# A change to a kernel

A Trainium2 kernel in Tile. Each change is traced through the code before it is run; then its result is given, and at the end why.

## The inputs

From the reference program:

~~~python
D_MODEL = 1024
BATCH = 1
SEQ = 512
DEPTH = 2
N_A_LAYERS = DEPTH // 2
N_B_LAYERS = DEPTH - N_A_LAYERS
DN_ALPHA = (2 * DEPTH) ** 0.25
DN_BETA = (8 * DEPTH) ** -0.25
SSD_EXPAND = 2
SSD_D_INNER = SSD_EXPAND * D_MODEL
SSD_HEAD_DIM = 64
SSD_N_HEADS = SSD_D_INNER // SSD_HEAD_DIM
SSD_N_GROUPS = 8
SSD_HEADS_PER_GROUP = SSD_N_HEADS // SSD_N_GROUPS
SSD_D_STATE = 128
SSD_CONV = 4
SSD_CHUNK = 128
SSD_GN = SSD_N_GROUPS * SSD_D_STATE
SSD_CONV_DIM = SSD_D_INNER + 2 * SSD_GN
SSD_IN_DIM = 2 * SSD_D_INNER + 2 * SSD_GN + SSD_N_HEADS
SSD_DT_MIN = 0.001
SSD_DT_MAX = 0.1
MLA_N_HEADS = D_MODEL // 128
MLA_Q_RANK = 384
MLA_KV_RANK = 256
MLA_NOPE = 128
MLA_ROPE = 64
MLA_V = 128
ROPE_THETA = 10000.0
Q_BLOCK = 128
MAX_POS_OFFSET = 1024
FFN_HIDDEN = 2816
FFN_CONV = 3
LN_EPS = 1e-5
RMS_EPS = 1e-6
kernel_name = 'yoco_ssd_mla_convffn_deepnorm'
~~~

The reference program's inputs, by name, type and shape:

~~~text
x: float32 [1, 512, 1024]
positions: int32 [1, 512]
ssd_in_proj: float32 [1, 1024, 6176]
ssd_conv_w: float32 [1, 4, 4096]
ssd_conv_b: float32 [1, 4096]
ssd_dt_bias: float32 [1, 32]
ssd_A_log: float32 [1, 32]
ssd_D: float32 [1, 32]
ssd_norm_g: float32 [1, 2048]
ssd_out_proj: float32 [1, 2048, 1024]
kv_down_proj: float32 [1024, 320]
kv_norm_g: float32 [256]
kv_up_k: float32 [256, 1024]
kv_up_v: float32 [256, 1024]
q_down_proj: float32 [1, 1024, 384]
q_norm_g: float32 [1, 384]
q_up_proj: float32 [1, 384, 1536]
attn_out_proj: float32 [1, 1024, 1024]
ffn_up: float32 [2, 1024, 5632]
ffn_conv_w: float32 [2, 3, 5632]
ffn_conv_b: float32 [2, 5632]
ffn_down: float32 [2, 2816, 1024]
ln_mix_g: float32 [2, 1024]
ln_mix_b: float32 [2, 1024]
ln_ffn_g: float32 [2, 1024]
ln_ffn_b: float32 [2, 1024]
~~~

## The kernel

This version passes the check below. Parts that the changes do not touch are left out, as marked.

~~~python
from contextlib import ExitStack
import numpy as np
import concourse.bass as bass
import concourse.tile as tile
from concourse import mybir
from concourse.masks import make_identity
F32 = mybir.dt.float32
F32R = mybir.dt.float32r
BF16 = mybir.dt.bfloat16
I32 = mybir.dt.int32
AF = mybir.ActivationFunctionType
ALU = mybir.AluOpType
AX = mybir.AxisListType
PSUM = bass.MemoryType.PSUM
P = 128
SEQ = 512
NT = SEQ // P
DM = 1024
KT = DM // P
HID = 2816
HT = HID // P
ALPHA = 4.0 ** 0.25
LN_EPS = 1e-5
RMS_EPS = 1e-6
class WStream:
    def __init__(self, k, items, nb, nst, la):
        self.k, self.items, self.nb, self.nst, self.la = k, items, nb, nst, la
        self.loaded = 0
        self.split = 0
        self.done = 0
        self.st = {}
        self.w = {}
    def _load(self):
        i = self.loaded
        src, f = self.items[i]
        t = self.k.wst.tile([P, 1024], F32, name="wst")
        dst = t[:, :f]
        if len(src.shape) == 3:
            dst = dst.rearrange("p (a n) -> p a n", a=src.shape[1])
        self.k.nc.sync.dma_start(dst, src)
        self.st[i] = t
        self.loaded += 1
    def _split(self, nst=None):
# ... lines 44 to 49 left out
        h = self.k.wh.tile([P, 1024], F32R, name="wh")
        l = self.k.wl.tile([P, 1024], F32R, name="wl")
# ... lines 52 to 54 left out
        self.split += 1
        while self.loaded < min(len(self.items), self.split + (self.nst if nst is None else nst)):
            self._load()
    def ahead(self, i, la=None):
        lim = min(len(self.items), i + (self.la if la is None else la) + 1, self.done + self.nb)
        while self.split < lim:
            self._split()
    def get(self, i, la=None):
        self.ahead(i, la)
        assert self.split > i, (i, self.split, self.done)
        return self.w[i]
    def retire(self, i):
        assert i == self.done
        del self.w[i]
        self.done += 1
class K:
    def __init__(self, tc, ctx, nb=6, nst=3, la=4):
# ... lines 72 to 74 left out
        pool = lambda n, b, **kw: ctx.enter_context(tc.tile_pool(name=n, bufs=b, **kw))
# ... lines 76 to 84 left out
        self.warm = self.const.tile([P, P], F32, name="warm")
        nc.vector.memset(self.warm, 1.0)
        self.ident = self.const.tile([P, P], F32, name="ident")
        make_identity(nc, self.ident)
        self.mhalf = self.small.tile([P, 1], F32, name="mhalf")
        nc.gpsimd.memset(self.mhalf, -0.5)
        self.h = self.hp.tile([P, NT, DM], F32, name="h")
        self.pend = []
        self.st = {}
    def new_ht(self):
        self.htt = self.htp.tile([P, KT, 2, SEQ], F32R, name="ht")
        self.ht = [self.htt[:, k] for k in range(KT)]
        return self.ht
    def bank(self):
        return self.ps.tile([P, 512], F32, name="ps")
    def mm_a(self, out, w, xts, ts, c0=None, m=P, first=True, last=True):
        nc = self.nc
        wh, wl = w
        nk = len(xts)
        for p, (w, x) in enumerate(((wh, 0), (wl, 0), (wh, 1))):
            for k in range(nk):
                nc.tensor.matmul(out, w[:, k, :], xts[k][:, x, ts], start=first and p == 0 and k == 0,
                                 stop=last and p == 2 and k == nk - 1, skip_group_check=True)
    def mm_b(self, out, xt, tsl, wh, wl, start, stop):
        nc = self.nc
        nc.tensor.matmul(out, xt[:, 0, tsl], wh, start=start, stop=False, skip_group_check=True)
        nc.tensor.matmul(out, xt[:, 0, tsl], wl, start=False, stop=False, skip_group_check=True)
        nc.tensor.matmul(out, xt[:, 1, tsl], wh, start=False, stop=stop, skip_group_check=True)
    def load_ln(self, gb):
        nc = self.nc
        t = self.lnp.tile([P, 2, DM], F32, name="lngb")
        nc.sync.dma_start(t, gb.rearrange("(o a) d -> o a d", o=1).broadcast_to([P, 2, DM]))
        self.gb = t
    def add_mix(self, i, hf, ps, scale, last=False):
        hs = self.h[:, i, hf * 512:(hf + 1) * 512]
        kw = {}
        if last:
            if i not in self.st:
                self.st[i] = self.small.tile([P, 6], F32, name="lnst", bufs=4)
            kw["accum_out"] = self.st[i][:, hf:hf + 1]
        a, b = (hs, ps) if isinstance(scale, float) else (ps, hs)
        self.nc.vector.scalar_tensor_tensor(hs, a, scale, b, op0=ALU.mult, op1=ALU.add, **kw)
    def ln_apply(self, i):
# ... lines 128 to 132 left out
        junk = self.junk[0].tile([P, DM], BF16, name="lnjunk", tag=self.junk[1])
# ... lines 134 to 142 left out
    def ln_last(self, i, bs, out):
# ... lines 144 to 146 left out
        t = self.small.tile([P, 6], F32, name="lnlast")
        c, qa, qb, sb, nmu, sa = (t[:, j:j + 1] for j in range(6))
        d, q, v, e, rstd = (s[:, j:j + 1] for j in range(1, 6))
        junk = self.junk[0].tile([P, DM], BF16, name="lnjunk", tag=self.junk[1])
# ... lines 151 to 169 left out
    def transpose_h(self, i):
        nc = self.nc
        ts = slice(i * P, (i + 1) * P)
        for q in range(2):
            b = self.bank()
            for j in range(4):
                k = q * 4 + j
                nc.tensor.transpose(b[:, j * P:(j + 1) * P], self.h[:, i, k * P:(k + 1) * P], self.ident)
            bv = b.rearrange("p (k t) -> p k t", k=4)
            hi = self.htt[:, q * 4:(q + 1) * 4, 0, ts]
            nc.scalar.copy(hi, bv)
            nc.vector.tensor_tensor(self.htt[:, q * 4:(q + 1) * 4, 1, ts], bv, hi, op=ALU.subtract)
    def flush(self):
        for f in self.pend:
            f()
        self.pend = []
# ... lines 186 to 198 left out
def conv3_silu_gate(k, pools, bg, bv, cw, c, gt):
# ... lines 200 to 202 left out
    for b, ch in ((bg, c), (bv, c + HT)):
        a = fw.tile([P, SEQ], F32, name="acc")
# ... lines 205 to 213 left out
def ffn(k, ws, base, cwp, gb, la=2, out=None, mid=None):
    nc, tc = k.nc, k.tc
    with ExitStack() as c:
        pool = lambda n, b: c.enter_context(tc.tile_pool(name=n, bufs=b))
        pools = {"fw": pool("fw", 4), "gt": pool("gt", 12), "cw": pool("cw", 1)}
        k.junk = (pools["fw"], "acc")
        cw = pools["cw"].tile([P, 2 * HT, 4], F32, name="cw")
        nc.sync.dma_start(cw, cwp)
        k.load_ln(gb)
        n = base
        for r in range(2):
            gts = []
            def finish(ci, bg, bv):
                gt = pools["gt"].tile([P, 2, SEQ], F32R, name="gt")
                conv3_silu_gate(k, pools, bg, bv, cw, ci, gt)
                gts.append(gt)
            c0 = r * 11
            if k.pend:
                bs = [k.bank() for _ in range(4)]
                wv = lambda i, la=None: [x.rearrange("p (k m) -> p k m", k=KT) for x in ws.get(n + i, la)]
                for i in range(4):
                    if i == 3:
                        k.flush()
                    k.mm_a(bs[i][:, :256], wv(i, 3 - i), k.ht, slice(0, 256))
                for i in range(4):
                    k.mm_a(bs[i][:, 256:], wv(i), k.ht, slice(256, 512))
                    ws.retire(n + i)
                    if i % 2:
                        ws.ahead(n + i + 1)
                        finish(c0 + i // 2, bs[i - 1], bs[i])
                n += 4
                c0 += 2
            for ci in range(c0, r * 11 + 11):
                bg, bv = k.bank(), k.bank()
                ws.ahead(n + 1)
                for b, i in ((bg, n), (bv, n + 1)):
                    w = [x.rearrange("p (k m) -> p k m", k=KT) for x in ws.get(i)]
                    k.mm_a(b, w, k.ht, slice(0, 512))
                    ws.retire(i)
                n += 2
                ws.ahead(n)
                finish(ci, bg, bv)
            if mid and not r:
                mid()
            for hf in range(2):
                sl = slice(hf * 512, (hf + 1) * 512)
                final = r == 1 and hf == 1
                if not final:
                    bs = [k.bank() for _ in range(NT)]
                    for j in range(0, 11, 2):
                        m = min(2, 11 - j)
                        wh, wl = ws.get(n)
                        for jj in range(m):
                            for i in range(NT):
                                k.mm_b(bs[i], gts[j + jj], slice(i * P, (i + 1) * P), wh[:, jj * 512:(jj + 1) * 512],
                                       wl[:, jj * 512:(jj + 1) * 512], j + jj == 0, j + jj == 10)
                        ws.retire(n)
                        n += 1
                    ws.ahead(n)
                    for i in range(NT):
                        k.add_mix(i, hf, bs[i], ALPHA if r == 0 else 1.0, r == 1)
                else:
                    if out is None:
                        k.new_ht()
                    def piece(i, b, c0, c1, retire):
                        for jc in range(6):
                            wh, wl = ws.get(n + jc)
                            for jj in range(2 if jc < 5 else 1):
                                j = jc * 2 + jj
                                o = slice(jj * 512 + c0, jj * 512 + c1)
                                k.mm_b(b, gts[j], slice(i * P, (i + 1) * P), wh[:, o], wl[:, o], j == 0, j == 10)
                            if retire:
                                ws.retire(n + jc)
                    for i in range(NT):
                        if out is not None and i == NT - 1:
                            bs = [k.bank(), k.bank()]
                            for e in range(2):
                                piece(i, bs[e][:, :256], e * 256, e * 256 + 256, e == 1)
                            k.ln_last(i, [v[:, :256] for v in bs], out[i * P:(i + 1) * P, :])
                            continue
                        b = k.bank()
                        piece(i, b, 0, 512, i == NT - 1)
                        if i == NT - 1:
                            ws.ahead(n + 6, la)
                        k.add_mix(i, hf, b, 1.0, True)
                        if out is None and i:
                            k.transpose_h(i - 1)
                        k.ln_apply(i)
                        if out is not None:
                            for f in range(2):
                                fs = slice(f * 512, (f + 1) * 512)
                                nc.sync.dma_start(out[i * P:(i + 1) * P, fs], k.h[:, i, fs])
                    n += 6
    if out is None:
        k.pend = [lambda: k.transpose_h(NT - 1)]
    return n
NH, HD, NG, HPG, NS = 32, 64, 8, 4, 128
GC = HPG * HD
ZW = GC + NH
ZDT = ((0, 3), (3, 5), (5, 8))
XT = ((0, 1), (1, 2), (2, 3), (3, 5), (5, 7), (7, 8))
OUT_AT = {2: 0, 3: 1, 4: 2, 5: 3, 7: 4}
WARM = 9
LAG = [18, 13, 6, 10, 8, 13]
DRAM = bass.MemoryType.DRAM
def ssd_items(xbc, zdt, zw, ow):
    it = []
    for a, b in ZDT:
        it.append((zdt[:, a:b, :], (b - a) * ZW))
    for g in range(NG):
        for t in (16 + g, 24 + g, 2 * g, 2 * g + 1):
            it.append((xbc[t], 1024))
        it += [(zw[j], 1024) for j in (2 * g + 1, 2 * g + 2) if 2 < j + 1 <= 2 * NG]
        if g in OUT_AT:
            it += [(ow[r * P:(r + 1) * P, :], 1024) for r in (2 * OUT_AT[g], 2 * OUT_AT[g] + 1)]
    it += [(ow[r * P:(r + 1) * P, :], 1024) for r in range(2 * NG - 6, 2 * NG)]
    return it
def ssd(k, ws, base, xT, x, cwp, hv, ngp, gb):
    nc, tc = k.nc, k.tc
    with ExitStack() as cx:
        pool = lambda n, b, **kw: cx.enter_context(tc.tile_pool(name=n, bufs=b, **kw))
        one = pool("s1", 1)
        cvp = pool("cv", 8)
        thp = pool("th", 2)
        k.junk = (thp, "th")
        ytp = pool("yt", 7)
        par = pool("s0", 1)
        drp = pool("drp", 1, space=DRAM)
        cw = par.tile([P, 32, 5], F32, name="cw4")
        rstd = par.tile([P, NG, NT], F32, name="rstd")
        ng = par.tile([P, 2, 16], F32, name="ng")
        hb = par.tile([P, 2, NH], F32, name="hb")
        ht = k.new_ht()
        tri = one.tile([P, P], F32, name="tri")
        nc.gpsimd.memset(tri, 1.0)
        nc.gpsimd.affine_select(tri, tri, pattern=[[1, P]], compare_op=ALU.is_ge, fill=0.0, base=0, channel_multiplier=-1)
        ones = one.tile([P, P], F32, name="ones")
        nc.gpsimd.memset(ones, 1.0)
        xv = xT.rearrange("(k p) n -> p k n", p=P)
        warm = k.bank()
        for _ in range(WARM):
            nc.tensor.matmul(warm[:, :P], k.warm, k.warm, start=True, stop=True)
        xs = {}
        w0 = k.wst.tile([P, 1024], F32, name="wst")
        ws.loaded = 1
        for a, e in XT:
            st = ytp.tile([P, 1024], F32, name="xst", tag="yT")
            nc.sync.dma_start(st[:, :(e - a) * 512].rearrange("p (k n) -> p k n", k=e - a), xv[:, a:e, :])
            for j in range(a, e):
                xs[j] = st[:, (j - a) * 512:(j - a + 1) * 512]
            if a < 3:
                nc.sync.dma_start(w0[:, a * ZW:e * ZW].rearrange("p (k m) -> p k m", k=1), ws.items[0][0][:, a:e, :])
            elif e < KT:
                ws._load()
            else:
                nc.sync.dma_start(hb, hv.rearrange("(o a) d -> o a d", o=1).broadcast_to([P, 2, NH]))
        nc.sync.dma_start(cw, cwp)
        nc.sync.dma_start(ng, ngp)
        G = {}
        n = [base]
        def bulk():
            b = k.bank()
            w = [v.rearrange("p (k m) -> p k m", k=KT) for v in ws.get(n[0])]
            k.mm_a(b, w, ht, slice(0, SEQ))
            ws.retire(n[0])
            n[0] += 1
            ws.ahead(n[0])
            return b
        def a_tile(ch):
            b = bulk()
            t = cvp.tile([P, SEQ], F32, name="cv")
            nc.scalar.activation(t, b, AF.Identity, bias=cw[:, ch, 4:5], scale=cw[:, ch, 3:4])
            for d in range(1, 4):
                nc.vector.scalar_tensor_tensor(t[:, d:], b[:, :SEQ - d], cw[:, ch, 3 - d:4 - d], t[:, d:], op0=ALU.mult, op1=ALU.add)
            th = thp.tile([P, SEQ], F32, name="th")
            nc.scalar.activation(th, t, AF.Tanh)
            nc.vector.scalar_tensor_tensor(t, th, 1.0, t, op0=ALU.add, op1=ALU.mult)
            return t
        D = {}
        def dt_part1(bs):
            W = NT * NH
            sc = cvp.tile([P, SEQ], F32, name="cv")
            t0, t1, t2, t3 = (sc[:, i * W:(i + 1) * W] for i in range(4))
            dt = one.tile([P, NT, NH], F32, name="dt")
            dta = one.tile([P, NT, NH], F32, name="dta")
            dtf = dt.rearrange("p c h -> p (c h)")
            hbb = hb.unsqueeze(2)
            for c in range(NT):
                nc.vector.tensor_tensor(t0[:, c * NH:(c + 1) * NH], bs[c][:, GC:ZW], hb[:, 0], op=ALU.add)
            nc.vector.scalar_tensor_tensor(t1, t0, -1.0, t0, op0=ALU.mult, op1=ALU.min)
            nc.scalar.activation(t1, t1, AF.Exp)
            nc.scalar.activation(hb[:, 1], hb[:, 1], AF.Exp)
            nc.vector.tensor_scalar(t2, t1, 2.0, None, op0=ALU.add)
            nc.vector.reciprocal(t2, t2)
            nc.vector.tensor_tensor(t1, t1, t2, op=ALU.mult)
            nc.vector.tensor_tensor(t2, t1, t1, op=ALU.mult)
            nc.vector.tensor_scalar(t3, t2, 2.0 / 17.0, None, op0=ALU.mult)
            for m in (15, 13, 11, 9, 7, 5, 3):
                nc.vector.scalar_tensor_tensor(t3, t3, 2.0 / m, t2, op0=ALU.add, op1=ALU.mult)
            nc.vector.scalar_tensor_tensor(t3, t3, 2.0, t1, op0=ALU.add, op1=ALU.mult)
            nc.vector.scalar_tensor_tensor(dtf, t0, 0.0, t3, op0=ALU.max, op1=ALU.add)
            nc.vector.scalar_tensor_tensor(dta, dt, -1.0, hbb[:, 1].broadcast_to([P, NT, NH]), op0=ALU.mult, op1=ALU.mult)
            D.update(dt=dt, dta=dta)
        def dt_part2():
            dta = D["dta"]
            W = NT * NH
            dtaf = dta.rearrange("p c h -> p (c h)")
            b1, b2 = k.bank(), k.bank()
            for c in range(NT):
                nc.tensor.matmul(b2[:NH, c * P:(c + 1) * P], dta[:, c, :], tri, start=True, stop=True)
            nc.tensor.matmul(b1[:, :W], tri, dtaf, start=True, stop=True)
            nc.tensor.matmul(b1[:, W:2 * W], ones, dtaf, start=True, stop=True)
            cT = cvp.tile([P, SEQ], F32, name="cv")
            nc.scalar.copy(cT[:NH, :], b2[:NH, :])
            cumd = drp.tile([NH, SEQ], F32, name="cumd")
            nc.sync.dma_start(cumd, cT[:NH, :])
            cum = one.tile([P, NT, NH], F32, name="cum")
            ecl = one.tile([P, NT, NH], F32, name="ecl")
            wend = one.tile([P, NT, NH], F32, name="wend")
            fl = lambda t: t.rearrange("p c h -> p (c h)")
            nc.scalar.copy(fl(cum), b1[:, :W])
            nc.vector.tensor_tensor(fl(wend), b1[:, W:2 * W], fl(cum), op=ALU.subtract)
            nc.scalar.activation(fl(ecl), b1[:, W:2 * W], AF.Exp)
            nc.scalar.activation(fl(wend), fl(wend), AF.Exp)
            nc.vector.tensor_tensor(fl(wend), fl(wend), fl(D["dt"]), op=ALU.mult)
            D.update(cum=cum, ecl=ecl, wend=wend, cumd=cumd)
        def bc(t, g, c0, c1, part=P):
            return t[:, c0:c1, g * HPG:(g + 1) * HPG].unsqueeze(3).broadcast_to([P, c1 - c0, HPG, HD])
        def v4(t, c):
            return t.rearrange("p (c k d) -> p c k d", c=c, k=HPG)
        def z_gate(z, b):
            nc.scalar.activation(z, b, AF.Tanh, scale=0.5)
            nc.vector.scalar_tensor_tensor(z, z, 1.0, b, op0=ALU.add, op1=ALU.mult)
        def chain(g):
            S = G[g]
            heads = [(t, e, 2 * t + e) for t in range(2) for e in range(2)]
            def s0():
                W = one.tile([P, HPG, SEQ], F32, name="W")
                S["W"] = W
                nc.sync.dma_start(W, D["cumd"][g * HPG:(g + 1) * HPG, :].unsqueeze(0).broadcast_to([P, HPG, SEQ]))
            def s1():
                bt, ct = S["B"], S["C"]
                b1, b2 = k.bank(), k.bank()
                for c in range(NT):
                    sl = slice(c * P, (c + 1) * P)
                    nc.tensor.matmul(b1[:, sl], bt[:, sl], ct[:, sl], start=True, stop=True)
                for c in range(NT - 1):
                    sl = slice(c * P, (c + 1) * P)
                    nc.tensor.transpose(b2[:, sl], bt[:, sl], k.ident)
                cbm = one.tile([P, NT, P], F32, name="cbm")
                nc.vector.tensor_tensor(cbm, b1.rearrange("p (c t) -> p c t", c=NT), tri.unsqueeze(1).broadcast_to([P, NT, P]), op=ALU.mult)
                bk = one.tile([P, 3 * P], F32, name="bk")
                nc.scalar.copy(bk, b2[:, :3 * P])
                S["bk"], S["cbm"] = bk, cbm
                W = S["W"]
                CE = S["CE"] = one.tile([P, HPG, SEQ - P], F32, name="CE")
                nc.scalar.activation(CE, W[:, :, P:], AF.Exp)
                nc.gpsimd.tensor_tensor(CE, CE, ct[:, P:].unsqueeze(1).broadcast_to([P, HPG, SEQ - P]), op=ALU.mult)
                for h in range(HPG):
                    for c in range(NT):
                        w = W[:, h, c * P:(c + 1) * P]
                        nc.scalar.activation(w, w, AF.Relu, bias=D["cum"][:, c, g * HPG + h:g * HPG + h + 1], scale=-1.0)
                nc.scalar.activation(W, W, AF.Exp, scale=-1.0)
            def s2():
                bb = [k.bank(), k.bank()]
                for c in range(NT):
                    for t in range(2):
                        o = (c % 2) * GC + t * P
                        nc.tensor.transpose(bb[c // 2][:, o:o + P], S["X"][t][:, c * P:(c + 1) * P], k.ident)
                xdt = one.tile([P, NT, GC], F32, name="xdt")
                wx = one.tile([P, NT - 1, GC], F32, name="wx")
                W = S["W"]
                nc.vector.tensor_tensor(W, W, S["cbm"].rearrange("p c t -> p (c t)").unsqueeze(1).broadcast_to([P, HPG, SEQ]), op=ALU.mult)
                for q in range(2):
                    src = v4(bb[q], 2)
                    c0 = 2 * q
                    f = lambda t, a, b: t[:, a:b].rearrange("p c (k d) -> p c k d", k=HPG)
                    nc.vector.tensor_tensor(f(xdt, c0, c0 + 2), src, bc(D["dt"], g, c0, c0 + 2), op=ALU.mult)
                    c1 = min(c0 + 2, 3)
                    nc.vector.tensor_tensor(f(wx, c0, c1), src[:, :c1 - c0], bc(D["wend"], g, c0, c1), op=ALU.mult)
                S.update(xdt=xdt, wx=wx)
            def s3():
                pa, pb = k.bank(), k.bank()
                for c in range(3):
                    o = (pa, pa, pb)[c][:, (c % 2) * GC:(c % 2 + 1) * GC]
                    nc.tensor.matmul(o, S["bk"][:, c * P:(c + 1) * P], S["wx"][:, c, :], start=True, stop=True)
                st = [one.tile([P, GC], F32, name=f"st{c}") for c in range(3)]
                nc.scalar.copy(st[0], pa[:, :GC])
                for c in (1, 2):
                    o = (pa, pa, pb)[c][:, (c % 2) * GC:(c % 2 + 1) * GC]
                    v = lambda t: t.rearrange("p (k d) -> p k d", k=HPG)
                    nc.vector.tensor_tensor(v(st[c]), v(st[c - 1]), bc(D["ecl"], g, c, c + 1)[:, 0], op=ALU.mult)
                    nc.vector.tensor_tensor(st[c], st[c], o, op=ALU.add)
                yb = [k.bank(), k.bank()]
                for c in range(NT):
                    for t, e, h in heads:
                        nc.tensor.matmul(yb[t][e * HD:(e + 1) * HD, c * P:(c + 1) * P], S["xdt"][:, c, h * HD:(h + 1) * HD],
                                         S["W"][:, h, c * P:(c + 1) * P], start=c == 0, stop=c == 0, skip_group_check=True)
                S.update(st=st, yb=yb)
            def s4():
                yb = S["yb"]
                for c in range(1, NT):
                    for t, e, h in heads:
                        nc.tensor.matmul(yb[t][e * HD:(e + 1) * HD, c * P:(c + 1) * P], S["st"][c - 1][:, h * HD:(h + 1) * HD],
                                         S["CE"][:, h, (c - 1) * P:c * P], start=False, stop=True, skip_group_check=True)
                q = [thp.tile([P, SEQ], F32, name="th") for _ in range(2)]
                for t in range(2):
                    j = 2 * g + t
                    y = S["X"][t]
                    nc.vector.scalar_tensor_tensor(y, y, ng[:, 1, j:j + 1], yb[t], op0=ALU.mult, op1=ALU.add)
                    nc.vector.scalar_tensor_tensor(y, y, 0.5, S["z"][t], op0=ALU.mult, op1=ALU.mult)
                    nc.scalar.activation(q[t], y, AF.Square)
                    yt = ytp.tile([P, 2, SEQ], F32R, name="yT")
                    sc = ng[:, 0, j:j + 1]
                    nc.scalar.activation(yt[:, 0, :], y, AF.Copy, scale=sc)
                    nc.vector.scalar_tensor_tensor(yt[:, 1, :], y, sc, yt[:, 0, :], op0=ALU.mult, op1=ALU.subtract)
                    S.setdefault("yT", []).append(yt)
                S["sq"] = one.tile([P, SEQ], F32, name="sq", tag="wx")
                nc.vector.tensor_tensor(S["sq"], q[0], q[1], op=ALU.add)
            def s5():
                b = k.bank()
                for c in range(NT):
                    nc.tensor.matmul(b[32 * c:32 * c + 32, :P], ones[:, :32], S["sq"][:, c * P:(c + 1) * P], start=True, stop=True)
                S["ss"] = one.tile([P, P], F32, name="ss")
                nc.scalar.copy(S["ss"], b[:, :P])
            def s6():
                b = k.bank()
                nc.tensor.transpose(b[:, :P], S["ss"], k.ident)
                rs = rstd[:, g]
                nc.vector.tensor_scalar(rs, b[:, 0:P:32], 1.0 / GC, LN_EPS, op0=ALU.mult, op1=ALU.add)
                nc.gpsimd.tensor_tensor(rs, rs, k.mhalf.broadcast_to([P, NT]), op=ALU.pow)
            S.update(s0=s0, s1=s1, s2=s2, s3=s3, s4=s4, s5=s5, s6=s6)
        T = [0.0]
        todo = []
        ran = {}
        def later(key, fn, t0, after):
            todo.append((key, fn, t0, after))
        def tick(dt_us):
            T[0] += dt_us
            again = True
            while again:
                again = False
                for e in list(todo):
                    key, fn, t0, after = e
                    if T[0] >= t0 and all(p in ran and T[0] >= ran[p] + d for p, d in after):
                        todo.remove(e)
                        fn()
                        ran[key] = T[0]
                        again = True
        def start_w(g):
            G[g]["s0"]()
            ran["w", g] = T[0]
        def z_tile(g, t):
            z = one.tile([P, SEQ], F32, name="zs", bufs=3)
            G[g].setdefault("z", []).append(z)
            z_gate(z, bulk())
            tick(5.2)
        def z_turn():
            zs = G[0]["z"] = [one.tile([P, SEQ], F32, name="zs", bufs=3) for _ in range(2)]
            for t in range(2):
                b = k.bank()
                for c in range(NT):
                    nc.tensor.transpose(b[:, c * P:(c + 1) * P], D["z0"][:, c, t * P:(t + 1) * P], k.ident)
                nc.scalar.copy(zs[t], b)
        def z_dt():
            zs = D["z0"] = one.tile([P, NT, GC], F32, name="z0", tag="CE")
            bs = [k.bank() for _ in range(NT)]
            c = -1
            h0, l0 = k.wh.tile([P, 1024], F32R, name="wh"), k.wl.tile([P, 1024], F32R, name="wl")
            ws.w[0] = h0, l0
            ws.split = 1
            for kk in range(KT):
                t = ht[kk]
                nc.scalar.copy(t[:, 0, :], xs[kk])
                nc.vector.tensor_tensor(t[:, 1, :], xs[kk], t[:, 0, :], op=ALU.subtract)
                if kk in [a for a, _ in ZDT]:
                    c += 1
                    if c:
                        ws._split()
                if not c:
                    o = slice(kk * ZW, (kk + 1) * ZW)
                    nc.scalar.copy(h0[:, o], w0[:, o])
                    nc.vector.tensor_tensor(l0[:, o], w0[:, o], h0[:, o], op=ALU.subtract)
                a, e = ZDT[c]
                wh, wl = (v[:, :(e - a) * ZW].rearrange("p (k m) -> p k m", k=e - a)[:, kk - a] for v in ws.w[n[0] + c])
                for p, (x_, w) in enumerate(((0, wh), (0, wl), (1, wh))):
                    for i in range(NT):
                        nc.tensor.matmul(bs[i][:, :ZW], t[:, x_, i * P:(i + 1) * P], w, start=kk == 0 and p == 0,
                                         stop=kk == KT - 1 and p == 2, skip_group_check=True)
                if kk == e - 1:
                    ws.retire(n[0] + c)
            n[0] += len(ZDT)
            dt_part1(bs)
            nc.vector.tensor_scalar(cw, cw, 0.5, None, op0=ALU.mult)
            ws.ahead(n[0])
            for i in range(NT):
                nc.scalar.activation(zs[:, i, :], bs[i][:, :GC], AF.Tanh, scale=0.5)
                nc.vector.scalar_tensor_tensor(zs[:, i, :], zs[:, i, :], 1.0, bs[i][:, :GC], op0=ALU.add, op1=ALU.mult)
        def yt(r):
            return G[r // 2]["yT"][r % 2]
        def out_part(g, i, stats=False, retire=None):
            w = [ws.get(n[0] + OFF[g] + j) for j in range(2)]
            for hf in range(2):
                b = k.bank()
                o = slice(hf * 512, (hf + 1) * 512)
                for j in range(2):
                    k.mm_b(b, G[g]["yT"][j], slice(i * P, (i + 1) * P), w[j][0][:, o], w[j][1][:, o], j == 0, j == 1)
                    if retire and hf == 1:
                        ws.retire(n[0] + OFF[g] + j)
                k.add_mix(i, hf, b, rstd[:, g, i:i + 1], stats)
        def out_block(g):
            OFF[g] = 0
            for i in range(NT):
                out_part(g, i, retire=i == NT - 1)
                if i == NT - 1:
                    n[0] += 2
                    ws.ahead(n[0])
                tick(2.6)
        OFF = {}
        for g in range(NG):
            G[g] = {}
            chain(g)
        for g in range(NG):
            S = G[g]
            if g == 0:
                z_dt()
            S["B"] = a_tile(16 + g)
            if g == 1:
                nc.sync.dma_start(k.h, x.rearrange("(i p) d -> p i d", p=P))
            if g == 2:
                for i in range(NT):
                    nc.scalar.mul(k.h[:, i, :], k.h[:, i, :], ALPHA)
            tick(5.2)
            S["C"] = a_tile(24 + g)
            def v1(g=g):
                if g:
                    G[g - 1]["s4"]()
                if g > 1:
                    G[g - 2]["s6"]()
                G[g]["s1"]()
            def v2(g=g):
                if g:
                    G[g - 1]["s5"]()
                G[g]["s2"]()
            def v3(g=g):
                if g == NG - 1:
                    G[g - 1]["s6"]()
                G[g]["s3"]()
                if g + 1 < NG:
                    start_w(g + 1)
            later((1, g), v1, T[0] + LAG[0], [(("w", g), 0.0)])
            if g == 0:
                def dt2():
                    dt_part2()
                    start_w(0)
                later("dt2", dt2, T[0] + LAG[5], [])
            tick(5.2)
            S["X"] = [a_tile(2 * g)]
            tick(5.2)
            S["X"].append(a_tile(2 * g + 1))
            if g == 0:
                z_turn()
            later((2, g), v2, T[0] + LAG[1], [((1, g), LAG[3])])
            later((3, g), v3, 0.0, [((2, g), LAG[2])])
            if g == NG - 1:
                later((4, g), S["s4"], 0.0, [((3, g), 5.0)])
                later((5, g), S["s5"], 0.0, [((4, g), LAG[4])])
                later((6, g), S["s6"], 0.0, [((5, g), 2.6)])
            tick(5.2)
            if g:
                z_tile(g, 1)
            if g + 1 < NG:
                z_tile(g + 1, 0)
            if g == NG - 1:
                k.load_ln(gb)
            if g in OUT_AT:
                out_block(OUT_AT[g])
        out_block(NG - 3)
        OFF.update({NG - 2: 0, NG - 1: 2})
        for i in range(2):
            out_part(NG - 2, i)
            tick(2.6)
        while todo:
            tick(1.0)
        k.new_ht()
        for i in range(NT):
            if i >= 2:
                out_part(NG - 2, i, retire=i == NT - 1)
            if i == NT - 1:
                k.transpose_h(1)
            out_part(NG - 1, i, stats=True, retire=i == NT - 1)
            if i == NT - 1:
                n[0] += 4
                ws.ahead(n[0], 2)
            if i == 2:
                k.transpose_h(0)
            k.ln_apply(i)
    k.pend = [lambda: k.transpose_h(NT - 2), lambda: k.transpose_h(NT - 1)]
    return n[0]
AH, QR, KVR, RD = 8, 384, 256, 64
SCALE = (128 + 64) ** -0.5
TWO_PI_HI = 6.28125
TWO_PI_MID = 0.0019340515136718750
TWO_PI_LO = 2.0 * np.pi - TWO_PI_HI - TWO_PI_MID
ROUND = 12582912.0
def mla_items(dw, vw, rw, hw, ow):
    it = [(dw[j], 1024) for j in range(4)] + [(dw[j][:, :768], 768) for j in (4, 5)]
    rv = rw.rearrange("(k p) n -> p k n", p=P)
    it += [(rv[:, 0:2, :], 1024), (rv[:, 2:3, :], 512)]
    vv = vw.rearrange("(k p) n -> p k n", p=P)
    it += [(vv[:, :, hf * 512:(hf + 1) * 512], 1024) for hf in range(2)]
    it += [(hw[h], 640) for h in range(AH)]
    it += [(ow[j * P:(j + 1) * P, :], 1024) for j in range(AH)]
    return it
def rope_tables(k, pos, freq):
    nc = k.nc
    c = k.const
    N = NT * 32
    pi = k.small.tile([P, NT], I32, name="posi")
    nc.sync.dma_start(pi, pos)
    fr = k.small.tile([P, 32], F32, name="freq")
    nc.sync.dma_start(fr, freq.broadcast_to([P, 32]))
    pf = k.small.tile([P, NT], F32, name="posf")
    nc.vector.tensor_copy(pf, pi)
    cs = c.tile([P, 2, NT, 32], F32, name="cossin")
    t = c.tile([P, 2, N], F32, name="ropet")
    a, m = t[:, 0], t[:, 1]
    v = lambda x: x.rearrange("p (c f) -> p c f", c=NT)
    nc.vector.tensor_tensor(v(a), pf.unsqueeze(2).broadcast_to([P, NT, 32]), fr.unsqueeze(1).broadcast_to([P, NT, 32]), op=ALU.mult)
    nc.vector.tensor_scalar(m, a, float(1.0 / (2.0 * np.pi)), ROUND, op0=ALU.mult, op1=ALU.add)
    nc.vector.tensor_scalar(m, m, ROUND, None, op0=ALU.subtract)
    for w in (TWO_PI_HI, TWO_PI_MID, TWO_PI_LO):
        nc.vector.scalar_tensor_tensor(a, m, -float(w), a, op0=ALU.mult, op1=ALU.add)
    lim = float(np.float32(3.1415925))
    sn = cs[:, 1].rearrange("p c f -> p (c f)")
    co = cs[:, 0].rearrange("p c f -> p (c f)")
    nc.vector.tensor_scalar(sn, a, lim, -lim, op0=ALU.min, op1=ALU.max)
    nc.vector.tensor_scalar(co, a, float(np.pi / 2), None, op0=ALU.add)
    nc.vector.tensor_scalar(m, co, float(np.pi), -2.0 * float(np.pi), op0=ALU.is_gt, op1=ALU.mult)
    nc.vector.tensor_tensor(co, co, m, op=ALU.add)
    nc.vector.tensor_scalar(co, co, lim, -lim, op0=ALU.min, op1=ALU.max)
    csf = cs.rearrange("p a c f -> p (a c f)")
    nc.scalar.activation(csf, csf, AF.Sin)
    k.cs = cs
def rope(k, dst, ps, i, nh, tmp):
    nc = k.nc
    cos = k.cs[:, 0, i, :].unsqueeze(1).broadcast_to([P, nh, 32])
    sin = k.cs[:, 1, i, :].unsqueeze(1).broadcast_to([P, nh, 32])
    x1, x2 = ps[:, :, 0:32], ps[:, :, 32:64]
    d1, d2 = dst[:, :, 0:32], dst[:, :, 32:64]
    t = tmp[:, :, 0:32]
    nc.vector.tensor_tensor(d1, x1, cos, op=ALU.mult)
    nc.vector.tensor_tensor(t, x2, sin, op=ALU.mult)
    nc.vector.tensor_tensor(d1, d1, t, op=ALU.subtract)
    nc.vector.tensor_tensor(d2, x2, cos, op=ALU.mult)
    nc.vector.tensor_tensor(t, x1, sin, op=ALU.mult)
    nc.vector.tensor_tensor(d2, d2, t, op=ALU.add)
def mla(k, ws, base, ngp, gb):
    nc, tc = k.nc, k.tc
    with ExitStack() as cx:
        pool = lambda n, b, **kw: cx.enter_context(tc.tile_pool(name=n, bufs=b, **kw))
        one = pool("a1", 1)
        otp = pool("ot", 7)
        two = pool("a2", 2)
        k.junk = (one, "E3")
        ng = one.tile([P, QR + KVR], F32, name="ang", tag="E3")
        nc.sync.dma_start(ng, ngp.broadcast_to([P, QR + KVR]))
        mi = k.const.tile([P, 2, P], F32R, name="cmask", tag="ropet")
        mask, identr = mi[:, 0], mi[:, 1]
        nc.vector.tensor_copy(identr, k.ident)
        m0 = one.tile([P, P], F32, name="cmask0", tag="E0")
# ... lines 785 to 788 left out
        cTt = one.tile([P, 5, 2, SEQ], F32R, name="cT")
        cT = [cTt[:, j] for j in range(5)]
        ka = one.tile([P, SEQ], F32R, name="ka")
        kb = one.tile([P, SEQ], F32R, name="kb")
        qr = one.tile([P, NT, AH * RD], F32, name="qr")
        n = [base]
        tok = {}
        def down(i):
# ... lines 797 to 807 left out
            for c, (j, o, kk, off, w) in enumerate(plan):
                wh, wl = ws.get(n[0] + j)
                last = o.shape[1] == QR and kk == 7 or o.shape[1] != QR and kk == 7
                k.mm_b(o, ht[kk], ts, wh[:, off:off + w], wl[:, off:off + w], kk == 0, last)
                if i == NT - 1 and (c == len(plan) - 1 or plan[c + 1][0] != j):
                    ws.retire(n[0] + j)
            if i == NT - 1:
                n[0] += 6
                ws.ahead(n[0])
            t = one.tile([P, 768], F32, name="ctok", tag=f"PT{i % 2}")
            ss = two.tile([P, 2, 2], F32, name="css")
# ... lines 819 to 826 left out
            tmp = one.tile([P, AH, 32], F32, name="rtmp", tag="E1")
# ... lines 828 to 843 left out
        V = {}
        voff = [2]
        def v_tile(i, hf, retire=False):
            b = k.bank()
            wh, wl = ws.get(n[0] + voff[0] + hf)
            for kk in range(2):
                k.mm_b(b, cT[3 + kk], slice(i * P, (i + 1) * P), wh[:, kk * 512:(kk + 1) * 512], wl[:, kk * 512:(kk + 1) * 512], kk == 0, kk == 1)
            if not V:
                V["t"] = k.htp.tile([P, KT, 2, SEQ], F32R, name="ht")
            v = V["t"][:, 2 * i + hf]
            nc.scalar.copy(v[:, 0], b)
            nc.vector.tensor_tensor(v[:, 1], b, v[:, 0], op=ALU.subtract)
            V[i, hf] = v
        def qr_tile(i):
            b = k.bank()
            w = [ws.get(n[0] + j) for j in range(2)]
            for kk in range(3):
                o = (kk % 2) * 512
                k.mm_b(b, cT[kk], slice(i * P, (i + 1) * P), w[kk // 2][0][:, o:o + 512], w[kk // 2][1][:, o:o + 512], kk == 0, kk == 2)
            tmp = one.tile([P, AH, 32], F32, name="rtmp", tag="E1")
            rope(k, qr[:, i].rearrange("p (h d) -> p h d", h=AH), b.rearrange("p (h d) -> p h d", h=AH), i, AH, tmp)
# ... lines 865 to 870 left out
        H = {}
        def qk(h, off=0):
            S = H.setdefault(h, {})
# ... lines 874 to 876 left out
            k.mm_a(bk, [v[:, 3:5] for v in w], cT[3:], slice(0, SEQ))
            if not off:
                ws.retire(n[0])
                n[0] += 1
                ws.ahead(n[0])
            for nm, b, sc in (("q", bq, SCALE), ("k", bk, 1.0)):
                t = one.tile([P, 2, SEQ], F32R, name=f"{nm}T")
# ... lines 884 to 886 left out
        def qk_rope(h):
            if h % 2 == 0:
                b = k.bank()
                for i in range(NT):
                    nc.tensor.transpose(b[:, i * P:(i + 1) * P], qr[:, i, h * RD:(h + 2) * RD], k.ident)
                for e in range(2):
                    t = one.tile([P, SEQ], F32R, name=f"qrT{e}")
                    s = b[e * RD:(e + 1) * RD, :]
                    nc.scalar.activation(t[:RD], s, AF.Copy, scale=SCALE)
                    nc.vector.scalar_tensor_tensor(t[RD:], s, SCALE, t[:RD], op0=ALU.mult, op1=ALU.subtract)
                    H.setdefault(h + e, {})["r"] = t
        def scores(h):
            S = H[h]
            S["E"] = []
            for i in range(NT):
                b = k.bank()
                L = (i + 1) * P
                qs = slice(i * P, L)
                o = b[:, :L]
                q, kk, r = S["q"], S["k"], S["r"]
                mm = lambda l, m, s, e: nc.tensor.matmul(o, l, m, start=s, stop=e, skip_group_check=True)
                mm(q[:, 0, qs], kk[:, 0, :L], True, False)
                mm(q[:, 0, qs], kk[:, 1, :L], False, False)
                mm(q[:, 1, qs], kk[:, 0, :L], False, False)
                mm(r[:, qs], ka[:, :L], False, False)
                mm(r[:, qs], kb[:, :L], False, False)
                nc.tensor.matmul(b[:, qs], identr, mask, start=False, stop=True, skip_group_check=True)
                m = two.tile([P, 4], F32, name="smx", bufs=4)
                nc.vector.tensor_reduce(m[:, 0:1], o, axis=AX.X, op=ALU.max, negate=True)
                e = one.tile([P, L], F32, name=f"E{i}")
                nc.scalar.activation(e, o, AF.Exp, bias=m[:, 0:1], accum_out=m[:, 1:2])
# ... lines 918 to 920 left out
        def ptrans(h):
            S = H[h]
            S["P"] = []
            for j in range(NT):
                b = k.bank()
                for i in range(j, NT):
                    nc.tensor.transpose(b[:, i * P:(i + 1) * P], S["E"][i][:, j * P:(j + 1) * P], k.ident)
                t = one.tile([P, 2, SEQ - j * P], F32R, name=f"PT{j}")
                nc.scalar.copy(t[:, 0], b[:, j * P:])
                nc.vector.tensor_tensor(t[:, 1], b[:, j * P:], t[:, 0], op=ALU.subtract)
                S["P"].append(t)
        def pv(h):
            S = H.pop(h)
            b = k.bank()
            vs = slice((h % 4) * P, (h % 4 + 1) * P)
            for j in range(NT):
                v, p = V[j, h // 4], S["P"][j]
                o = b[:, j * P:]
                mm = lambda l, m, s, e: nc.tensor.matmul(o, l, m, start=s, stop=e, skip_group_check=True)
                mm(v[:, 0, vs], p[:, 0], j == 0, False)
                mm(v[:, 0, vs], p[:, 1], False, False)
                mm(v[:, 1, vs], p[:, 0], False, j == NT - 1)
            t = otp.tile([P, 2, SEQ], F32R, name="oT")
# ... lines 944 to 947 left out
        def out_piece(k0, nk, i, scale, stats):
            w = [ws.get(n[0] + j) for j in range(nk)]
            bs = [k.bank(), k.bank()]
            for hf in range(2):
                for j in range(nk):
                    o = slice(hf * 512, (hf + 1) * 512)
                    k.mm_b(bs[hf], oT[k0 + j], slice(i * P, (i + 1) * P), w[j][0][:, o], w[j][1][:, o], j == 0, j == nk - 1)
                    if i == NT - 1 and hf == 1:
                        ws.retire(n[0] + j)
                if i == NT - 1 and hf == 1:
                    ws.ahead(n[0] + nk, 2)
                k.add_mix(i, hf, bs[hf], scale, stats)
# ... lines 960 to 985 left out
        for h in range(AH):
            if h + 1 < AH:
                qk(h + 1)
                qk_rope(h + 1)
            else:
                k.load_ln(gb)
                out_piece(0, 2, 0, ALPHA, False)
# ... lines 993 to 1001 left out
        for i in range(NT):
            out_piece(2, 6, i, 1.0, True)
            if i:
                k.transpose_h(i - 1)
# ... lines 1006 to 1008 left out
_INS = ['x', 'xT', 'pos', 'freq', 'xbc', 'zdt', 'zw', 'cw4', 'hv', 'sng', 'sow', 'dw', 'vw', 'rw', 'hw', 'aow', 'ang', 'up', 'down', 'cw3', 'gb']
_OUTS = [((SEQ, DM), 'float32')]
# ... lines 1011 to 1057 left out
def kernel(**inputs):
# ... lines 1059 to 1063 left out
    for name in _INS:
        v = np.ascontiguousarray(laid[name])
        arrays[f"in_{name}_dram"] = v
        args.append(nc.dram_tensor(f"in_{name}_dram", v.shape, mybir.dt.from_np(v.dtype), kind="ExternalInput").ap())
    for i, (shape, dtype) in enumerate(_OUTS):
        args.append(nc.dram_tensor(f"out_{i}_dram", shape, mybir.dt.from_np(np.dtype(dtype)), kind="ExternalOutput").ap())
# ... lines 1070 to 1074 left out
~~~

## The check

Each version is built for the chip and then run in the instruction-level simulator with its race detector on. The run must end, and the outputs must be finite and agree with the reference within bounds. A version can fail by a data race, a semaphore race, a deadlock, NaN or inf, wrong values, a read of memory that it has not written, or a refusal by the build. The simulator fills memory that was never written with NaN and refuses most reads of bytes that still belong to an earlier tile. Tile gives a tile its slot at its first write; tiles of one tag take their slots in the order in which the code first writes them, while other ready work may be reordered; a deadlock over slots is found when the kernel is built. The race detector takes semaphore waits and drains, with what follows from them, as order. Queue order serves between TensorE's matmuls and transposes, except in the row-tile case below; on another engine it does not order a compute instruction's write after an earlier compute instruction's read, whatever the distance. It also counts as data races, when nothing orders them, two engines on one PSUM bank and 32-partition quadrant, reads included; two matmuls from different row tiles of one tiling mode into one bank and quadrant; and two Pool instructions in which different Q7 cores both read or both write the same 16 partitions, the cores being counted from each operand's start partition. A wait on an engine's compute instruction covers its earlier compute instructions. Most reads of SBUF or PSUM bytes last written under another tensor's name are refused, padding included.

## Change 1, to the kernel above

~~~diff
--- before.py
+++ after.py
@@ -312,9 +312,9 @@
 ZW = GC + NH
 ZDT = ((0, 3), (3, 5), (5, 8))
 XT = ((0, 1), (1, 2), (2, 3), (3, 5), (5, 7), (7, 8))
-OUT_AT = {2: 0, 3: 1, 4: 2, 5: 3, 7: 4}
+OUT_AT = {3: 0, 4: 1, 5: 2, 6: 3, 7: 4}
 WARM = 9
-LAG = [18, 13, 6, 10, 8, 13]
+LAG = [15, 15, 7.6, 5, 7.6, 13]
 DRAM = bass.MemoryType.DRAM
 def ssd_items(xbc, zdt, zw, ow):
     it = []
@@ -540,6 +540,7 @@
                 b = k.bank()
                 nc.tensor.transpose(b[:, :P], S["ss"], k.ident)
                 rs = rstd[:, g]
+                S["rs"] = True
                 nc.vector.tensor_scalar(rs, b[:, 0:P:32], 1.0 / GC, LN_EPS, op0=ALU.mult, op1=ALU.add)
                 nc.gpsimd.tensor_tensor(rs, rs, k.mhalf.broadcast_to([P, NT]), op=ALU.pow)
             S.update(s0=s0, s1=s1, s2=s2, s3=s3, s4=s4, s5=s5, s6=s6)
@@ -612,6 +613,7 @@
         def yt(r):
             return G[r // 2]["yT"][r % 2]
         def out_part(g, i, stats=False, retire=None):
+            assert "rs" in G[g]
             w = [ws.get(n[0] + OFF[g] + j) for j in range(2)]
             for hf in range(2):
                 b = k.bank()
@@ -645,23 +647,27 @@
                     nc.scalar.mul(k.h[:, i, :], k.h[:, i, :], ALPHA)
             tick(5.2)
             S["C"] = a_tile(24 + g)
+            end = g == NG - 1
             def v1(g=g):
                 if g:
                     G[g - 1]["s4"]()
                 if g > 1:
                     G[g - 2]["s6"]()
                 G[g]["s1"]()
-            def v2(g=g):
-                if g:
+            def v2(g=g, end=end):
+                if g and not end:
                     G[g - 1]["s5"]()
                 G[g]["s2"]()
-            def v3(g=g):
-                if g == NG - 1:
-                    G[g - 1]["s6"]()
+            def v3(g=g, end=end):
+                if end:
+                    G[g - 1]["s5"]()
                 G[g]["s3"]()
-                if g + 1 < NG:
+                if not end:
                     start_w(g + 1)
-            later((1, g), v1, T[0] + LAG[0], [(("w", g), 0.0)])
+            def vend():
+                G[NG - 2]["s6"]()
+                G[NG - 1]["s4"]()
+            later((1, g), v1, T[0] + LAG[0], [(("w", g), 0.0)] + [((3, g - 1), LAG[3])] * (g > 0))
             if g == 0:
                 def dt2():
                     dt_part2()
@@ -673,10 +679,10 @@
             S["X"].append(a_tile(2 * g + 1))
             if g == 0:
                 z_turn()
-            later((2, g), v2, T[0] + LAG[1], [((1, g), LAG[3])])
+            later((2, g), v2, 0.0, [((1, g), 7.6 if end else LAG[1])])
             later((3, g), v3, 0.0, [((2, g), LAG[2])])
-            if g == NG - 1:
-                later((4, g), S["s4"], 0.0, [((3, g), 5.0)])
+            if end:
+                later((4, g), vend, 0.0, [((3, g), LAG[3])])
                 later((5, g), S["s5"], 0.0, [((4, g), LAG[4])])
                 later((6, g), S["s6"], 0.0, [((5, g), 2.6)])
             tick(5.2)
~~~

### Trace

1. Hunks in order.
 (a) `OUT_AT` becomes {3:0,4:1,5:2,6:3,7:4}. It moves `ow` items in `ssd_items` and the `out_block` calls (ps banks, yT, wh/wl, k.h).
 (b) `LAG` becomes [15,15,7.6,5,7.6,13], which changes every lag but dt2's.
 (c) `s6` sets `S["rs"]`, and `out_part` asserts it. Both act on the Python side only.
 (d) In group 7, `s5(6)` moves from v2 to v3 (sq in tag "wx", ss), and `s6(6)` moves from v3 to the new `vend`, ahead of `s4(7)`.
 (e) (1,g) also waits for (3,g-1)+5. (2,g) waits for (1,g)+15 (7.6 for g=7), with t0 = 0.

2. Weight order. Do items match consumption? After group g come xbc ×4, then zw[2g+1] and zw[2g+2], then two `ow` rows if g is in OUT_AT. The loop body runs four `a_tile`, `z_tile(g,1)`, `z_tile(g+1,0)`, then `out_block(OUT_AT[g])`. Both use the same dictionary. Rows 0..9 go out at g=3..7, and the tail `range(10,16)` feeds `out_block(5)` and then 6 and 7 with OFF 0 and 2. The order is consistent. `nc.scalar.mul` of k.h by ALPHA is at g=2, before the first add_mix at g=3.

3. The clock, group 0. T=5.2 after B. (1,0) gets t0=20.2 and dt2 gets t0=18.2. The ticks give 10.4, 15.6, and 20.8 after `z_turn`. At 20.8 dt2 runs and sets ("w",0). The second pass of `while again` then runs v1(0) in the same tick. `s1(0)` reads B, C, W and cum, all produced. Its CE shares a tag with z0, whose last readers are the `z_turn` transposes, already issued. `[((3, g - 1), LAG[3])] * (g > 0)` is empty for g=0, so no absent key is asked for.

4. Groups 1 to 3. T=26.0 entering g=1. v2(0) runs at 36.4 (20.8+15=35.8) and v3(0) at 46.8. v1(1) runs at 52.0 (46.8+5=51.8), in z_tile(1,1)'s tick. In g=2, v2(1) is at 67.6, v3(1) at 78.0 and v1(2) at 83.2. In g=3, v2(2) is at 98.8, v3(2) at 109.2 and v1(3) at 114.4. `out_block(0)` starts at 119.6; `s6(0)` ran in v1(2), so the assertion holds. v2(3) runs at 130.0.

5. Groups 4 to 6. v3(3) is at 140.4 and v1(4) at 150.8; out_block(1) covers 161.2 to 171.6, with v2(4) at 166.4 inside it. v3(4) is at 176.8, v1(5) at 192.4, v2(5) at 208.0. v3(5) is at 218.4, v1(6) at 234.0, v2(6) at 249.6. Each out_block(g-3) at group g needs s6(g-3), issued in v1(g-1). That order is met every time.

6. Group 7 and the tail. v3(6) is at 260.0, v1(7) at 275.6 with s4(6), s6(5), s1(7). z_tile(7,1) ends at 280.8. out_block(4) ticks at 283.4 (v2(7): s2 only, threshold 283.2), 286.0, 288.6 and 291.2 (v3(7): s5(6), s3(7), threshold 291.0). out_block(5) reads rstd of 5, ready. It ticks 293.8 and 296.4 (threshold 296.2): `vend`, that is s6(6), s4(7). It ends at 301.6. `out_part(NG - 2, 0)` then finds "rs" in G[6]. The smallest margin there is 0.2, far above float error, and five microseconds remain after vend anyway. s5(7) runs at 304.2. s6(7) runs at 306.8 or in `while todo`, before any out_part(7, ·). No assertion fires.

7. Tag "wx", one slot. Its tiles are wx(g) from s2, then `S["sq"]` from s4. In groups 1 to 6, s5(g-1) stands in v2 before s2(g), so sq is read before wx(g) claims the slot. In group 7 the sequence is sq(6) at 275.6, wx(7)'s first write at 283.4, and sq(6)'s readers in s5(6) only at 291.2. Is that a cycle? The wx(7) write cannot be placed until s5(6)'s matmuls have been. These need sq(6) (from q[0], q[1], done in s4(6)), `ones`, and one bank. None comes from wx(7).

8. Banks while wx(7) is blocked. s2(7)'s two `bb` stay held, because `src` of both q feeds wx (q=1 writes c=2). Between them and s5(6)'s bank the code first writes six banks of out_part(4,1..3). Each is released by `add_mix`, which needs k.h, rstd of 4 and the matmul only. yb(6) was read by s4(6), and cbm(7)/bk(7) copies free s1(7)'s banks without wx. So six banks circulate and s5(6) gets one in first-write order. The weights for those parts come through wh/wl, whose slots are freed by matmuls independent of wx(7). The vector ops after the blocked write are other ready work and may pass it. s3(7), which reads wx(7), comes after s5(6) in code, so nothing ahead of s5(6) waits on it. The result is a stall absorbed by reordering, not a cycle.

9. ss, one slot. s5(6) writes ss(6) after s6(5) (v1(7), 275.6) read ss(5). s5(7) writes ss(7) after s6(6) in vend. In the middle, s5(4) at 208.0 follows s6(3) at 192.4. The order of writes and reads is kept.

10. Other single slots. W(g+1) is loaded by start_w, which still follows s3(g), the last reader of W(g). CE(g+1) and st(g+1) follow s4(g), because v1 puts s4 before s1. xdt(7) at 283.4 follows s3(6) at 260.0. sq(7) in vend follows s3(7)'s reading of wx(7).

11. zs, three slots. z(1,1) is the fourth tile and is first written just before s4(0) at 52.0, which reads G[0]'s pair. s4(0) needs yb(0), CE, st and X, and no new bank, while z_gate holds one bank. The vector and scalar work of s4(0) can precede it. The same shape recurs at 83.2 and 114.4. From g=4 on, s4(g-1) precedes z_tile(g,1).

12. yT, seven slots. Before out_block(0), groups 0, 1, 2 hold six. s4(3) at 150.8 comes after out_block(0) ended at 130.0, so again six. At s4(7), out_block(5) is half done: groups 5, 6 and 7 hold six. It fits.

13. cv, eight slots. X(g-1) now lives until v1(g), at latest the tick after z_tile(g,1): two plus B, C, X, X of group g make six. At g=0, sc, B, C, X, X and cT make six. It fits.

14. PSUM during longer yb lifetimes. yb(5) is held from 218.4 to 234.0, two banks out of eight, while a_tile takes one each. s3(7) to vend has two held and out_part takes two at a time. The yb tiles and out_part's groups keep separate banks, so no start flag of the one clears the other's bits; the two heads that start in one yb bank are on different quadrants.

15. Values. rstd[:, g] is written by s6(g) before out_part(g) reads it, for all eight groups. h receives each group once: 0..4 in OUT_AT, 5, then 6 over i=0..3 and 7 over i=0..3 with stats. No arithmetic changed, and no instruction gets a new operand. `__init__`, `_split`, and the item count handed to WStream are partly left out; the item total is unchanged.

16. Weighing. The riskiest new access is wx(7) written in code ahead of s5(6)'s read of sq(6). It closes because `nc.tensor.matmul(b[32 * c:32 * c + 32, :P], ones[:, :32], S["sq"]...` depends on nothing behind wx(7), and banks keep circulating. No fault was found in clock, weights, slots or values. The forecast is that the version passes, with a slot deadlock at wx as the residual risk.

Verdict before the run: it passes the check (chance of passing: 85 in 100).

### Result

The version passed the check. It also gave the right result on a Trainium2 chip.

## Why change 1 passed

A near version read memory that it had not written, or went out of bounds:

~~~text
RuntimeError: Attempt to read data for sbuf tensor rstd_112 (id: 11) accessed memory that's uninitialized
~~~

From that version to this one:

~~~diff
--- before.py
+++ after.py
@@ -313,7 +313,7 @@
 ZDT = ((0, 3), (3, 5), (5, 8))
 XT = ((0, 1), (1, 2), (2, 3), (3, 5), (5, 7), (7, 8))
-OUT_AT = {2: 0, 3: 1, 4: 2, 5: 3, 7: 4}
+OUT_AT = {3: 0, 4: 1, 5: 2, 6: 3, 7: 4}
 WARM = 9
-LAG = [18, 13, 6, 16, 8, 13]
+LAG = [15, 15, 7.6, 5, 7.6, 13]
 DRAM = bass.MemoryType.DRAM
 def ssd_items(xbc, zdt, zw, ow):
@@ -541,4 +541,5 @@
                 nc.tensor.transpose(b[:, :P], S["ss"], k.ident)
                 rs = rstd[:, g]
+                S["rs"] = True
                 nc.vector.tensor_scalar(rs, b[:, 0:P:32], 1.0 / GC, LN_EPS, op0=ALU.mult, op1=ALU.add)
                 nc.gpsimd.tensor_tensor(rs, rs, k.mhalf.broadcast_to([P, NT]), op=ALU.pow)
@@ -613,4 +614,5 @@
             return G[r // 2]["yT"][r % 2]
         def out_part(g, i, stats=False, retire=None):
+            assert "rs" in G[g]
             w = [ws.get(n[0] + OFF[g] + j) for j in range(2)]
             for hf in range(2):
@@ -646,4 +648,5 @@
             tick(5.2)
             S["C"] = a_tile(24 + g)
+            end = g == NG - 1
             def v1(g=g):
                 if g:
@@ -652,15 +655,18 @@
                     G[g - 2]["s6"]()
                 G[g]["s1"]()
-            def v2(g=g):
-                if g:
+            def v2(g=g, end=end):
+                if g and not end:
                     G[g - 1]["s5"]()
                 G[g]["s2"]()
-            def v3(g=g):
-                if g == NG - 1:
-                    G[g - 1]["s6"]()
+            def v3(g=g, end=end):
+                if end:
+                    G[g - 1]["s5"]()
                 G[g]["s3"]()
-                if g + 1 < NG:
+                if not end:
                     start_w(g + 1)
-            later((1, g), v1, T[0] + LAG[0], [(("w", g), 0.0)])
+            def vend():
+                G[NG - 2]["s6"]()
+                G[NG - 1]["s4"]()
+            later((1, g), v1, T[0] + LAG[0], [(("w", g), 0.0)] + [((3, g - 1), LAG[3])] * (g > 0))
             if g == 0:
                 def dt2():
@@ -674,8 +680,8 @@
             if g == 0:
                 z_turn()
-            later((2, g), v2, T[0] + LAG[1], [((1, g), LAG[3])])
+            later((2, g), v2, 0.0, [((1, g), 7.6 if end else LAG[1])])
             later((3, g), v3, 0.0, [((2, g), LAG[2])])
-            if g == NG - 1:
-                later((4, g), S["s4"], 0.0, [((3, g), 5.0)])
+            if end:
+                later((4, g), vend, 0.0, [((3, g), LAG[3])])
                 later((5, g), S["s5"], 0.0, [((4, g), LAG[4])])
                 later((6, g), S["s6"], 0.0, [((5, g), 2.6)])
~~~

The easiest break was the tail's first read of `rstd[:, g]` for group 6: `out_part(NG - 2, i)` is issued at T = 301.6. Tile orders a read only after writes already issued, so `s6` must be called first in Python. Here `v1(7)` runs at 275.6, `v2(7)` at 283.4 (7.6 later, rounded up to a tick), `v3(7)` at 291.2, and `vend`, which calls `G[NG - 2]["s6"]()`, at 296.4. That leaves 5.2 of the clock. The new `assert "rs" in G[g]` would stop any build that issues them the other way round.

In the near version LAG[3] was 16 and `(2, g)` waited for `((1, g), LAG[3])`. Recounted, its `v1(7)` came at 280.8, `v2(7)` at 299.0, and `v3(7)`, then the holder of `s6(6)`, was due only after 305.0, so at 306.8. `out_part(6, 0)` at 301.6 and `out_part(6, 1)` at 304.2 were issued before it and used `rstd[:, g, i:i + 1]` as a scale. The message names `rstd` as uninitialized but no group; by the recount groups 0 to 5 are in time, so the column is likely group 6's. The kernel before this change has LAG[3] = 10, which puts `s6(6)` at 299.0 and so protects it.

The trace in hindsight. Step 6 decided it: it clocked `vend` at 296.4 against the first read at 301.6. Steps 4 and 5 recount the same for the earlier groups. The pass settles the doubt of steps 7 and 8, that wx(7) is first written in code before s5(6) reads sq(6): the build found no slot deadlock. It also settles the zs order of step 11. The eight banks in steps 8 and 14, and the slot order, rest in part on the left-out `__init__`, which was not printed.

To carry over. When the lags or callbacks of a build-time scheduler change, run its clock to the last group and check that each producer is called before the code that reads its result, above all in the tail where no callback gates the reader.
